# FFN up-projection: first of the seven products widened to 512 columns, with its correction half folded in through a new SBUF buffer and the last gating step deferred by a pair

A Trainium2 kernel in raw Bass, reviewed for correctness before it was run.

## The reference

~~~python
import jax, jax.numpy as jnp
from jax import lax
import numpy as np
D_MODEL = 1024
BATCH = 1
SEQ = 512
DEPTH = 2
N_MEM = 256
N_MIXERS = 2
N_GLA = (DEPTH + 1) // 2
N_CONV = DEPTH // 2
GLA_HEADS = 4
GLA_DK = 128
GLA_DV = 256
GLA_QK = GLA_HEADS * GLA_DK
GLA_V = GLA_HEADS * GLA_DV
GLA_GATE_RANK = 16
GLA_GATE_NORM = 16.0
GLA_CHUNK = 64
CONV_CH = D_MODEL
CONV_WIDTH = 31
MEM_HEADS = 4
MEM_DH = 128
MEM_W = MEM_HEADS * MEM_DH
D_FF = 2816
ALPHA = (2 * DEPTH) ** 0.25
BETA = (8 * DEPTH) ** -0.25
LN_EPS = 1e-5
RMS_EPS = 1e-6
GLA_IN = 2 * GLA_QK + 2 * GLA_V + GLA_GATE_RANK + MEM_W
GLA_OUT_IN = GLA_V + MEM_W
CONV_IN = 2 * CONV_CH + MEM_W
CONV_OUT_IN = CONV_CH + MEM_W
kernel_name = "hybrid_gla_conformer_deepnorm_memory"
def layer_norm(x, g, b):
    xf = x.astype(jnp.float32)
    mu = jnp.mean(xf, -1, keepdims=True)
    var = jnp.mean(jnp.square(xf - mu), -1, keepdims=True)
    return ((xf - mu) * lax.rsqrt(var + LN_EPS) * g + b).astype(x.dtype)
def swiglu(x, w_gu, w_down):
    a, b = jnp.split(x @ w_gu, 2, axis=-1)
    return (jax.nn.silu(a) * b) @ w_down
def mem_attention(qm, mem, w_kv):
    B, S, _ = qm.shape
    k, v = jnp.split(mem @ w_kv, 2, axis=-1)
    q = qm.reshape(B, S, MEM_HEADS, MEM_DH)
    k = k.reshape(B, -1, MEM_HEADS, MEM_DH)
    v = v.reshape(B, -1, MEM_HEADS, MEM_DH)
    s = jnp.einsum('bshd,bmhd->bhsm', q, k).astype(jnp.float32) * (MEM_DH ** -0.5)
    p = jax.nn.softmax(s, axis=-1).astype(v.dtype)
    o = jnp.einsum('bhsm,bmhd->bshd', p, v)
    return o.reshape(B, S, MEM_W)
def gla_mix(h, w_gate2, b_gate, g_onorm):
    B, S, _ = h.shape
    N, C = S // GLA_CHUNK, GLA_CHUNK
    splits = [GLA_QK, 2 * GLA_QK, 2 * GLA_QK + GLA_V, 2 * GLA_QK + 2 * GLA_V,
              2 * GLA_QK + 2 * GLA_V + GLA_GATE_RANK]
    q, k, v, r, a, qm = jnp.split(h, splits, axis=-1)
    f32 = jnp.float32
    lg = jax.nn.log_sigmoid((a @ w_gate2 + b_gate).astype(f32)) / GLA_GATE_NORM
    def chunks(t, d):
        return t.astype(f32).reshape(B, N, C, GLA_HEADS, d).transpose(1, 0, 3, 2, 4)
    qc = chunks(q, GLA_DK) * (GLA_DK ** -0.5)
    kc = chunks(k, GLA_DK)
    vc = chunks(v, GLA_DV)
    bcum = jnp.cumsum(chunks(lg, GLA_DK), axis=3)
    b_last = bcum[:, :, :, -1, :]
    qe = qc * jnp.exp(bcum)
    ke = kc * jnp.exp(-bcum)
    kd = kc * jnp.exp(b_last[:, :, :, None, :] - bcum)
    causal = jnp.tril(jnp.ones((C, C), dtype=bool))
    att = jnp.where(causal, jnp.einsum('nbhid,nbhjd->nbhij', qe, ke), 0.0)
    o_intra = jnp.einsum('nbhij,nbhje->nbhie', att, vc)
    def step(state, inp):
        qe_n, kd_n, v_n, bl_n = inp
        o = jnp.einsum('bhcd,bhde->bhce', qe_n, state)
        state = state * jnp.exp(bl_n)[..., None] + jnp.einsum('bhcd,bhce->bhde', kd_n, v_n)
        return state, o
    s0 = jnp.zeros((B, GLA_HEADS, GLA_DK, GLA_DV), f32)
    _, o_inter = lax.scan(step, s0, (qe, kd, vc, b_last))
    o = (o_intra + o_inter).transpose(1, 0, 3, 2, 4).reshape(B, S, GLA_HEADS, GLA_DV)
    o = o * lax.rsqrt(jnp.mean(jnp.square(o), -1, keepdims=True) + RMS_EPS) * g_onorm
    o = o.reshape(B, S, GLA_V) * jax.nn.silu(r.astype(f32))
    return o.astype(h.dtype), qm
def conv_mix(h, w_dw, b_dw, ln_g, ln_b):
    a, gt, qm = jnp.split(h, [CONV_CH, 2 * CONV_CH], axis=-1)
    u = a * jax.nn.sigmoid(gt)
    u = lax.conv_general_dilated(
        u, w_dw[:, None, :], window_strides=(1,), padding=[(CONV_WIDTH - 1, 0)],
        dimension_numbers=('NWC', 'WIO', 'NWC'), feature_group_count=CONV_CH) + b_dw
    u = jax.nn.silu(layer_norm(u, ln_g, ln_b))
    return u, qm
def setup_inputs(seed: int = 0) -> dict:
    key = jax.random.key(seed)
    ks = jax.random.split(key, 20)
    nrm = lambda k, shape, s: jax.random.normal(k, shape, jnp.float32) * s
    return {
        "x": nrm(ks[0], (BATCH, SEQ, D_MODEL), 1.0),
        "mem": nrm(ks[1], (BATCH, N_MEM, D_MODEL), 1.0),
        "ln_g": 1.0 + nrm(ks[2], (DEPTH, 3, D_MODEL), 0.01),
        "ln_b": nrm(ks[3], (DEPTH, 3, D_MODEL), 0.01),
        "ffn1_w_gu": nrm(ks[4], (DEPTH, D_MODEL, 2 * D_FF), D_MODEL ** -0.5),
        "ffn1_w_down": nrm(ks[5], (DEPTH, D_FF, D_MODEL), BETA * D_FF ** -0.5),
        "ffn2_w_gu": nrm(ks[6], (DEPTH, D_MODEL, 2 * D_FF), D_MODEL ** -0.5),
        "ffn2_w_down": nrm(ks[7], (DEPTH, D_FF, D_MODEL), BETA * D_FF ** -0.5),
        "mem_w_kv": nrm(ks[8], (DEPTH, D_MODEL, 2 * MEM_W), D_MODEL ** -0.5),
        "gla_w_in": nrm(ks[9], (N_GLA, D_MODEL, GLA_IN), D_MODEL ** -0.5),
        "gla_w_gate2": nrm(ks[10], (N_GLA, GLA_GATE_RANK, GLA_QK), GLA_GATE_RANK ** -0.5),
        "gla_b_gate": nrm(ks[11], (N_GLA, GLA_QK), 0.01),
        "gla_g_onorm": 1.0 + nrm(ks[12], (N_GLA, GLA_DV), 0.01),
        "gla_w_out": nrm(ks[13], (N_GLA, GLA_OUT_IN, D_MODEL), BETA * GLA_OUT_IN ** -0.5),
        "conv_w_in": nrm(ks[14], (N_CONV, D_MODEL, CONV_IN), D_MODEL ** -0.5),
        "conv_w_dw": nrm(ks[15], (N_CONV, CONV_WIDTH, CONV_CH), CONV_WIDTH ** -0.5),
        "conv_b_dw": nrm(ks[16], (N_CONV, CONV_CH), 0.01),
        "conv_ln_g": 1.0 + nrm(ks[17], (N_CONV, CONV_CH), 0.01),
        "conv_ln_b": nrm(ks[18], (N_CONV, CONV_CH), 0.01),
        "conv_w_out": nrm(ks[19], (N_CONV, CONV_OUT_IN, D_MODEL), BETA * CONV_OUT_IN ** -0.5),
    }
def reference(x, mem, ln_g, ln_b, ffn1_w_gu, ffn1_w_down, ffn2_w_gu, ffn2_w_down, mem_w_kv,
              gla_w_in, gla_w_gate2, gla_b_gate, gla_g_onorm, gla_w_out,
              conv_w_in, conv_w_dw, conv_b_dw, conv_ln_g, conv_ln_b, conv_w_out):
    for i in range(DEPTH):
        j = i // N_MIXERS
        x = layer_norm(ALPHA * x + 0.5 * swiglu(x, ffn1_w_gu[i], ffn1_w_down[i]), ln_g[i, 0], ln_b[i, 0])
        if i % N_MIXERS == 0:
            y, qm = gla_mix(x @ gla_w_in[j], gla_w_gate2[j], gla_b_gate[j], gla_g_onorm[j])
            w_out = gla_w_out[j]
        else:
            y, qm = conv_mix(x @ conv_w_in[j], conv_w_dw[j], conv_b_dw[j], conv_ln_g[j], conv_ln_b[j])
            w_out = conv_w_out[j]
        m = mem_attention(qm, mem, mem_w_kv[i])
        x = layer_norm(ALPHA * x + jnp.concatenate([y, m], axis=-1) @ w_out, ln_g[i, 1], ln_b[i, 1])
        x = layer_norm(ALPHA * x + 0.5 * swiglu(x, ffn2_w_gu[i], ffn2_w_down[i]), ln_g[i, 2], ln_b[i, 2])
    return x
_drawn_inputs = setup_inputs
def setup_inputs(seed=0):
    import zlib
    import numpy as np
    out = dict(_drawn_inputs(seed))
    spreads = {}
    factors = {'gla_w_gate2': 3.108,
     'gla_b_gate': 24.252,
     'gla_g_onorm': 55.629,
     'conv_b_dw': 8.0,
     'conv_ln_g': 53.668,
     'conv_ln_b': 54.165,
     'mem': 3.328,
     'mem_w_kv': 3.24}
    for name, (base, spread) in spreads.items():
        noise = np.random.default_rng([zlib.crc32(name.encode()), seed]).standard_normal(out[name].shape)
        drawn = base * np.exp(spread * noise) if base else spread * noise
        out[name] = __import__('jax').numpy.asarray(drawn.astype(out[name].dtype))
    for name, factor in factors.items():
        out[name] = (out[name] * factor).astype(out[name].dtype)
    return out
~~~

## The kernel before

This version passed the check below.

Parts that the change does not touch are left out, as marked.

~~~python
from contextlib import ExitStack
import concourse.bass as bass
from concourse import mybir
ALU = mybir.AluOpType
ACT = mybir.ActivationFunctionType
F32 = mybir.dt.float32
F32R = mybir.dt.float32r
I32 = mybir.dt.int32
AX_X = mybir.AxisListType.X
P = 128
SEQ = 512
D = 1024
DK = D // P
TB = SEQ // P
NMEM = 256
MB = NMEM // P
FF = 2816
FK = FF // P
HEADS = 4
DKH = 128
CHUNK = 64
NCH = SEQ // CHUNK
RANK = 16
WIDTH = 31
PAD = WIDTH - 1
DEPTH = 2
ALPHA = (2 * DEPTH) ** 0.25
LN_EPS = 1e-5
RMS_EPS = 1e-6
GATE_NORM = 16.0
MEM_SCALE = P ** -0.5
GLA_SCALE = DKH ** -0.5
OUT_K = 12
ALIGN = 112
ROW_G, ROW_B = 0, DEPTH * 3 * DK
ROW_BDW = 2 * ROW_B
ROW_CG, ROW_CB = ROW_BDW + DK, ROW_BDW + 2 * DK
ROW_GATE = ROW_BDW + 3 * DK
ROW_ONORM = ROW_GATE + HEADS
ROWS = ROW_ONORM + 2
KV_N = 0
N_FFN = FK + 16
FFN_N = [8, 70, 108, 168]
GLA_N, GLA_OUT_N = 46, 62
CONV_N, CONV_OUT_N = 146, 160
DIAG_N = CONV_N + 10
N_CHUNKS = 206
DOWN_K = [4, 4, 7, 7]
A_K, B_K = 4, 8
PE_C = 6
EARLY = 9
CONV_BLOCK = [0, 1, 2, 3, None, None, 6, 7, 4, 5]
TAP_BLOCK = [0, 2, 4]
GLU_BLOCK = [0, 1, 2, 3, 6, 7, 4, 5]
GLU_EVAC = [2, 4, 6, 8, 14, 16, 18, 20]
LATE = 3
TAPS_K = [8, 8, 7, 7]
DIAG_PAIR = [3, 5, 7]
PE_TAPS = sum(TAPS_K)
PLAIN = 2
PER_FFN = 2 * FK - 2 * PLAIN
SUMMED = FK - 2 * PLAIN
KEPT = 6
UP_BANKS = [(2, 3), (6, 7)]
DECAYED = [0, 1, 2, 3]
STATE_BANK = [(6, 0), (7, 0), (7, 256)]
LN_FFN = [0, 2, 3, 6]
LN_GLA_OUT, LN_CONV, LN_CONV_OUT = 1, 4, 5
LN_ROW = {0: 0, 1: 1, 2: 2, 3: 3, 5: 4, 6: 5}
HALVED = [6, 4, 6, 6, DK, 4, 6]
UNIT = [0, 2, 4, 6, 8, 9, 11]
HALF = SEQ // 2
def before(counts):
    return [sum(counts[:i]) for i in range(len(counts))]
Y_BASE = before(HALVED)
ACC_BASE = before([d - 1 for d in HALVED])
HALF_BASE = before([2 * (DK - d) for d in HALVED])
EVEN_BASE = before([6, 8, 6, 6, 0, 8, 6])
DOWN_BANKS = [(0, 1), (6, 7), (2, 3), ((0, 1), (6, 4))]
OUT_BANKS = [(0, 1), (2, 3), ((0, 1, 2, 3), (0, 1, 2, 3))]
FIN_BANK = [7, 6, 4, 7]
ROW_BANK = [(2, 3), (0, 1)]
LAST_ROWS = [(0, 0, 0, 4), (0, 1, 0, 4), (1, 0, 0, 4), (1, 1, 0, 2), (1, 1, 2, 2)]
def half_no(ln, h, d):
    return HALF_BASE[ln] + (DK - HALVED[ln]) * h + d - HALVED[ln]
def half_even(ln, h, d):
    first = HALVED[ln]
    return EVEN_BASE[ln] + first // 2 + (DK - first) * h + (d - first) // (1 + h) + 1
def x_base(ln, h=1):
    return DK * (UNIT[ln] + h + 1)
def tokens(ln, h):
    return slice(0, SEQ) if HALVED[ln] == DK else slice(HALF * h, HALF * h + HALF)
def blocks(ln, h):
    return range(TB) if HALVED[ln] == DK else range(2 * h, 2 * h + 2)
RES_BASE = [0, 16, 32, 48, 64, 64, 80]
RES_PER = 2
def gated_by(f, i):
    return PER_FFN * f + (2 * i if isinstance(i, int) and i < PLAIN else 4 * i - 2 * PLAIN)
def summed(f, i, g):
    return SUMMED * f - 2 * PLAIN + 2 * i + g
def build(nc, a, out):
    kv_dram = nc.dram_tensor("kv_scratch", (DEPTH, P, 2048), F32, kind="Internal").ap()
    diag_dram = nc.dram_tensor("diag_scratch", (len(TAPS_K), 2, P, 8, 2 * P), F32, kind="Internal").ap()
    lo_dram = nc.dram_tensor("lo_scratch", (EARLY, P, 8, 256), F32, kind="Internal").ap()
    with ExitStack() as ctx:
        def sem(name):
            return ctx.enter_context(nc.semaphore(name))
        def views(*specs):
            got = []
            with ExitStack() as part:
                for n, (name, shape, dt) in enumerate(specs):
                    got.append(part.enter_context(nc.sbuf_tensor(name, shape, dt)))
            return got
        def sb(name, shape, dt=F32):
            return ctx.enter_context(nc.sbuf_tensor(name, shape, dt))
        w_tap_hi = sb("w_tap_hi", [P, 2 * WIDTH], F32R)
        w_tap_lo = sb("w_tap_lo", [P, 2 * WIDTH], F32R)
        tiny = sb("tiny", [P, 72])
        prm = sb("prm", [P, ROWS])
        w_dw = sb("w_dw", [P, DK * WIDTH])
        ident = sb("ident", [P, P])
        ones = sb("ones", [P, P])
        small = sb("small", [P, 16])
        exp_last = sb("exp_last", [P, HEADS, NCH])
        align = sb("align", [P, ALIGN])
        x_both = sb("x_both", [P, 2, DK, SEQ], F32R)
        xhi, xlo = x_both[:, 0, :, :], x_both[:, 1, :, :]
        ex1_hi, ex1_lo, s12_0 = views(
            ("ex1_hi", [P, 3, 4, P], F32R), ("ex1_lo", [P, 3, 4, P], F32R), ("s12_0", [P, 2, 4, P], F32))
        u = sb("u", [P, DK, SEQ])
        raw = sb("raw", [P, 2, 8, 256])
        whi = sb("whi", [P, 2, 8, 256], F32R)
        wlo = sb("wlo", [P, 2, 8, 256], F32R)
        diag_tmp, = views(("diag_tmp", [P, 8, 2 * P], F32R))
        early_raw, early_hi, early_lo = views(
            ("early_raw", [P, 4, 256], F32), ("early_hi", [P, 4, 256], F32R), ("early_lo", [P, 4, 256], F32R))
        scratch = sb("scratch", [P, 9, SEQ])
        usum, qsum, shift, delta, rstd = (scratch[:, i, :] for i in range(5))
        sq = [scratch[:, 5, :], scratch[:, 6, :]]
        act_out = [scratch[:, 7, :], scratch[:, 8, :]]
        diag_rstd = rstd
        mean_sq, sq_mean, var, rs = tiny[:, 0:8], tiny[:, 8:12], tiny[:, 12:16], tiny[:, 16:20]
# ... lines 143 to 149 left out
        h_hi, h_lo = views(("h_hi", [P, FK, SEQ], F32R), ("h_lo", [P, FK, SEQ], F32R))
        ex0_hi, ex0_lo, t_both, hid = views(
            ("ex0_hi", [P, 3, 4, P], F32R), ("ex0_lo", [P, 3, 4, P], F32R),
            ("t_both", [P, 2, 4, 4, HALF], F32R), ("hid", [P, FK, SEQ], F32))
        t_hi, t_lo = t_both[:, 0, :, :, :], t_both[:, 1, :, :, :]
        *_, s12_1 = views(("h_hi_7", [P, FK, SEQ], F32R), ("h_7", [P, FK - 2, SEQ], F32), ("s12_1", [P, 2, 4, P], F32))
        *_, p5_copy = views(("h_hi_8", [P, FK, SEQ], F32R), ("h_8", [P, FK, SEQ], F32), ("p5_copy", [P, HALF], F32))
        qkv, mo_hi_g, mo_lo_g, qm_g, bk, ke, v_tok = views(
            ("qkv", [P, 16, SEQ], F32), ("mo_hi_g", [P, HEADS, SEQ], F32R), ("mo_lo_g", [P, HEADS, SEQ], F32R),
# ... lines 159 to 183 left out
        Z_BANK = [6, 7, 5, 4]
        def r_act(k):
            return qm_g[:, k, :] if k < 4 else r_late[:, k, :]
        R_BANK = [(2, 3), (2, 3), (2, 3), (0, 1)]
# ... lines 188 to 197 left out
        bank = [ctx.enter_context(nc.psum_tensor(f"bank{i}", [P, SEQ], F32)) for i in range(8)]
# ... lines 199 to 202 left out
        T_SUM = [(x11, x12, x11), (x12, x12, x22), (x22, x22, x11), (x21, x21, x22)]
        spare_hi, spare_lo = xhi[:, :, HALF:SEQ], xlo[:, :, HALF:SEQ]
        def a_spare(ln):
            return a_spare_g if ln == LN_GLA_OUT else a_spare_c
        def mean_at(ln):
            return bank[6][:, :] if HALVED[ln] == DK else bank[5][:, HALF:SEQ]
        rows_loaded, first_loaded, consts, gate_w_loaded = (
            sem(n) for n in ("rows_loaded", "first_loaded", "consts", "gate_w_loaded"))
# ... lines 211 to 216 left out
        kv_evac, kv_stored, kv_loaded, first_hi, first_lo = (
            sem(n) for n in ("kv_evac", "kv_stored", "kv_loaded", "first_hi", "first_lo"))
        silu_done, mul_done, h_hi_done, h_done = (
            sem(n) for n in ("silu_done", "mul_done", "h_hi_done", "h_done"))
        y_even, y_evac, res_done, u0_ready, u_acc, q_acc, sq_done = (
            sem(n) for n in ("y_even", "y_evac", "res_done", "u0_ready", "u_acc", "q_acc", "sq_done"))
# ... lines 223 to 237 left out
        lasts, q_local, q_block = sem("lasts"), sem("q_local"), sem("q_block")
        reset_done, att_clear, tap_init = sem("reset_done"), sem("att_clear"), sem("tap_init")
        rms_mm, rms_var, rms_rs, rms_diag, rms_bcast, y_scaled, y_ready, y_hi_done, y_done, gla_masks = (
            sem(n) for n in ("rms_mm", "rms_var", "rms_rs", "rms_diag", "rms_bcast", "y_scaled",
                             "y_ready", "y_hi_done", "y_done", "gla_masks"))
        diag_built, diag_stored = sem("diag_built"), sem("diag_stored")
        diag_loaded = [sem("diag_loaded0"), sem("diag_loaded1")]
        early_loaded, early_hi_done, early_done, early_stored = (
            sem(n) for n in ("early_loaded", "early_hi_done", "early_done", "early_stored"))
        conv_lo_loaded = [sem("conv_lo_loaded0"), sem("conv_lo_loaded1")]
        w_sum, ex_hi_ready, ex_lo_ready, part_mm, part_done, t_sum, t_hi_ready, t_ready = (
            sem(n) for n in ("w_sum", "ex_hi_ready", "ex_lo_ready", "part_mm", "part_done", "t_sum", "t_hi_ready", "t_ready"))
        fifth_lo = sem("fifth_lo")
        conv_evac, glu_done, taps_done, conv_pad, tap_split, cin_hi_done, cin_done = (
            sem(n) for n in ("conv_evac", "glu_done", "taps_done", "conv_pad", "tap_split",
                             "cin_hi_done", "cin_done"))
        fin_mm, fin_act, fin_dve, out_stored = (sem(n) for n in ("fin_mm", "fin_act", "fin_dve", "out_stored"))
        gain_loaded, fin_rows, rows_centred, b_hi_done = (
            sem(n) for n in ("gain_loaded", "fin_rows", "rows_centred", "b_hi_done"))
        second_loaded, second_hi, second_lo = (sem(n) for n in ("second_loaded", "second_hi", "second_lo"))
        third_hi, third_lo, fin_pool = sem("third_hi"), sem("third_lo"), sem("fin_pool")
        block = ctx.enter_context(nc.Block())
        @block.sync
        def _(sp):
            def load(n, s, src, free=None):
                if not isinstance(n, int) or n >= 2:
                    if free is None:
                        sp.wait_ge(lo_ready, n - 1)
# ... lines 266 to 268 left out
            def cols(w, c0, width=256):
                return w[:, :, bass.ds(c0, width)]
            def ffn(f):
                layer, which = divmod(f, 2)
                w_gu = a["ffn1_w_gu" if which == 0 else "ffn2_w_gu"][layer].rearrange("(k p) n -> p k n", p=P)
                w_dn = a["ffn1_w_down" if which == 0 else "ffn2_w_down"][layer].rearrange("(k p) n -> p k n", p=P)
                n0 = FFN_N[f]
                def diagonal_store(d):
                    sp.wait_ge(diag_built, d + 1)
# ... lines 278 to 288 left out
                else:
# ... lines 290 to 294 left out
                    def early_store(e):
                        to = lo_dram[bass.ds(e, 1), :, 4 * (f - 1):4 * f, :].rearrange("e p k n -> p (e k) n")
                        sp.dma_start(to, early_lo[:, :, :].bitcast(F32)).then_inc(early_stored, 16)
                    w_conv = a["conv_w_in"][0].rearrange("(k p) n -> p k n", p=P)
# ... lines 299 to 438 left out
        def _(pool):
# ... lines 440 to 476 left out
            def weight_sums(f, i, s):
                q = summed(f, i, s)
                pool.wait_ge(raw_loaded[s], 16 * (FFN_N[f] // 2 + (3 if f == 3 else 1) + i))
                if not isinstance(q, int) or q >= 2:
                    pool.wait_ge(ex_lo_ready, 2 * q - 2)
# ... lines 482 to 585 left out
        def _(act):
            def split_hi(turn, s, kc=8, width=256, late=False, used=None):
                n = 2 * turn + s
                if isinstance(n, int) and n >= N_CHUNKS:
                    return
                if not isinstance(n, int) or n >= 2:
                    act.wait_ge(w_used, n - 1 if used is None else used)
                loads = turn + 1 if not isinstance(turn, int) or n < DIAG_N else turn + 3
                if late:
                    loads = turn + 3
                elif isinstance(n, int) and CONV_N <= n < DIAG_N:
                    loads += sum(c is not None for c in CONV_BLOCK[s:n - CONV_N + 1:2])
                act.wait_ge(raw_loaded[s], 16 * loads)
                nc.scalar.copy(whi[:, s, 0:kc, 0:width], raw[:, s, 0:kc, 0:width]).then_inc(hi_ready, 1)
            def extra_hi(f, i, s):
                q = summed(f, i, s)
                act.wait_ge(w_sum, 4 * q + 4)
                nc.scalar.copy(ex_hi[s][:, 2], s4).then_inc(ex_hi_ready, 1)
                nc.scalar.copy(ex_hi[s][:, 0:2], s12[s][:, :, :, :]).then_inc(ex_hi_ready, 1)
            def next_hi(f, i, s):
                last = isinstance(i, int) and i == FK // 2 - 1
                if not isinstance(i, int) or PLAIN <= i + 1 < FK // 2:
                    act.wait_ge(w_sum, 4 * summed(f, i + 1, s) + 4)
                split_hi(FFN_N[f] // 2 + i + 1, s, DOWN_K[s] if last else 8, late=f == 3)
            def h_hi_parts(f, ks):
                for k in ks:
                    nc.scalar.copy(h_hi[:, k, :], hid[:, k, :]).then_inc(h_hi_done, 1)
            def ffn_pair(f, i):
                by_sums = not isinstance(i, int) or i >= PLAIN
                sums_next = not isinstance(i, int) or PLAIN <= i + 1 < FK // 2
                act.wait_ge(w_used, FFN_N[f] + 2 * i + 1)
                next_hi(f, i, 0)
                if not isinstance(i, int) or f + i > 0:
                    act.wait_ge(mul_done, gated_by(f, i))
                if by_sums:
                    for n, b in enumerate((0, 3, 2, 1)):
                        tok = slice(n % 2 * HALF, n % 2 * HALF + HALF)
                        nc.scalar.activation(act_out[n // 2][:, tok], bank[b][:, tok], ACT.Silu).then_inc(silu_done, 1)
                else:
                    for t in range(2):
                        nc.scalar.activation(act_out[t], bank[t][:, :], ACT.Silu).then_inc(silu_done, 1)
                if sums_next:
                    extra_hi(f, i + 1, 0)
                if isinstance(i, int) and i == FK // 2 - 1:
                    act.wait_ge(mul_done, gated_by(f, i))
                    h_hi_parts(f, range(KEPT))
                act.wait_ge(w_used, FFN_N[f] + 2 * i + 2)
                next_hi(f, i, 1)
                if sums_next:
                    extra_hi(f, i + 1, 1)
                if isinstance(i, int) and i == 0:
                    if f == 0:
                        act.wait_ge(kv_stored, 64)
                    for j, (to, _, _) in enumerate(T_SUM):
                        act.wait_ge(t_sum, 4 * f + j + 1)
                        nc.scalar.copy(t_hi[:, j], to).then_inc(t_hi_ready, 1)
                if f in (1, 2) and (not isinstance(i, int) or 0 < i <= EARLY):
                    act.wait_ge(early_loaded, 16 * (EARLY * (f - 1) + i))
                    nc.scalar.copy(early_hi[:, :, :], early_raw[:, :, :]).then_inc(early_hi_done, 1)
            def squares(ln, p):
                for t in range(2):
# ... lines 647 to 653 left out
                    nc.scalar.activation(sq[t], u[:, d, :], ACT.Square).then_inc(sq_done, 1)
            def half_squares(ln, h, ds):
                tok = tokens(ln, h)
                for d in ds:
                    act.wait_ge(y_half, half_no(ln, h, d) + 1)
                    if d - 2 < HALVED[ln]:
# ... lines 660 to 666 left out
            def spare_split_hi(f):
                n = FFN_N[f] + FK + 14
                act.wait_ge(res_done, RES_BASE[LN_FFN[f]] + RES_PER * DK)
                act.wait_ge(raw_loaded[0], 16 * (n // 2 + 1 if f < 3 else n // 2 + 3))
                nc.scalar.copy(spare_hi[:, 0:DOWN_K[2], :], raw[:, 0, 0:DOWN_K[2], :]).then_inc(hi_ready, 1)
            def down_pair(f, p):
                t0 = (FFN_N[f] + FK) // 2 + 2 * p
                if p == 3:
                    spare_split_hi(f)
                else:
# ... lines 677 to 679 left out
                    if p == 0:
                        act.wait_ge(mul_done, gated_by(f, FK // 2))
                        h_hi_parts(f, range(14, FK))
                split_hi(t0 + 1, 1, DOWN_K[3], late=f == 3)
# ... lines 684 to 827 left out
            for r in range(2):
                act.dma_start(w_gate2[RANK * r:RANK * r + RANK, :], a["gla_w_gate2"][0]).then_inc(gate_w_loaded, 16)
            def step(j, kc=8, width=256):
                act.wait_ge(w_used, GLA_N + j + 1)
                split_hi(t0 + (j + 2) // 2, j % 2, kc, width)
# ... lines 833 to 926 left out
            def conv_step(j, kc=8):
                act.wait_ge(w_used, CONV_N + j + 1)
                split_hi(t0 + (j + 2) // 2, j % 2, kc)
            def gated(j):
                n, b = GLU_EVAC.index(2 * (j + 1)), 2 * (j % 2)
                act.wait_ge(w_used, CONV_N + j + 1)
                nc.scalar.copy(conv_in[:, GLU_BLOCK[n], PAD:PAD + SEQ], bank[b][:, :]).then_inc(conv_evac, 1)
                if n >= 2:
                    act.wait_ge(glu_done, n - 1)
                nc.scalar.activation(act_out[n % 2], bank[b + 1][:, :], ACT.Sigmoid).then_inc(conv_evac, 1)
            for i in range(2):
                conv_step(2 * i)
# ... lines 939 to 1013 left out
        def _(dve):
# ... lines 1015 to 1035 left out
            def x_sums_lo(f):
                for j, (to, _, _) in enumerate(T_SUM):
                    dve.wait_ge(t_hi_ready, 4 * f + j + 1)
                    nc.vector.tensor_tensor(t_lo[:, j], to, t_hi[:, j].bitcast(F32), ALU.subtract).then_inc(t_ready, 1)
            def h_lo_parts(f, ks):
                for k in ks:
                    dve.wait_ge(h_hi_done, FK * f + k + 1)
                    nc.vector.tensor_tensor(h_lo[:, k, :], hid[:, k, :], h_hi[:, k, :].bitcast(F32), ALU.subtract).then_inc(h_done, 1)
            def plain_pair(f, i):
                if i == 0:
                    x_sums(f, (0, 1))
                else:
                    x_sums_lo(f)
                split_lo(FFN_N[f] + 2 * i + 2, 0)
                if i == 0:
                    x_sums(f, (2, 3))
                if i + 1 == PLAIN:
                    extra_lo(f, i + 1, 0)
                if f + i == 0:
                    dve.wait_ge(kv_stored, 64)
                for t in range(2):
                    dve.wait_ge(w_used, FFN_N[f] + 2 * i + 2)
                    dve.wait_ge(silu_done, gated_by(f, i) + t + 1)
                    nc.vector.tensor_tensor(hid[:, 2 * i + t, :], act_out[t], bank[UP_BANKS[i][t]][:, :], ALU.mult).then_inc(mul_done, 1)
                if i + 1 < PLAIN:
                    split_lo(FFN_N[f] + 2 * i + 3, 1)
            def combine(f, i, g, step):
                q, b = summed(f, i, g), 4 * g
                r1, r5 = bank[b][:, 0:HALF], bank[b + 1][:, HALF:SEQ]
                r6, r3 = bank[b + 2][:, 0:HALF], bank[b + 3][:, HALF:SEQ]
                dve.wait_ge(part_mm, 4 * q + step + 1)
                if step == 0:
                    nc.vector.tensor_scalar(r6, r1, -1.0, None, ALU.mult).then_inc(part_done, 1)
                elif step == 1:
                    nc.vector.tensor_copy(p5_copy[:, :], r5).then_inc(fifth_lo, 1)
                    dve.wait_ge(fifth_lo, q + 1)
                    nc.vector.tensor_tensor(p5_copy[:, :], bank[b + 1][:, 0:HALF], p5_copy[:, :], ALU.add).then_inc(part_done, 1)
                elif step == 2:
                    dve.wait_ge(part_done, 4 * q + 2)
                    nc.vector.scalar_tensor_tensor(out=r3, in0=r6, scalar=-1.0, in1=p5_copy[:, :], op0=ALU.mult,
                                                   op1=ALU.subtract).then_inc(part_done, 1)
                else:
                    nc.vector.tensor_tensor(r5, r6, p5_copy[:, :], ALU.add).then_inc(part_done, 1)
            def summed_pair(f, i):
                n, last = FFN_N[f] + 2 * i, isinstance(i, int)
                for step in range(3):
                    combine(f, i, 0, step)
                split_lo(n + 1, 1)
                combine(f, i, 0, 3)
                extra_lo(f, i, 1)
                if f in (1, 2):
                    dve.wait_ge(early_hi_done, EARLY * (f - 1) - 1 + i)
                    dve.wait_ge(early_stored, 16 * (EARLY * (f - 1) - 1 + i))
                    nc.vector.tensor_tensor(early_lo[:, :, :], early_raw[:, :, :], early_hi[:, :, :].bitcast(F32),
                                            ALU.subtract).then_inc(early_done, 1)
                for step in range(3):
                    combine(f, i, 1, step)
                split_lo(n + 2, 0, DOWN_K[0] if last else 8)
                if last:
                    h_lo_parts(f, range(2))
                combine(f, i, 1, 3)
                if last:
                    h_lo_parts(f, range(2, KEPT))
                else:
                    extra_lo(f, i + 1, 0)
                dve.wait_ge(w_used, n + 2)
                for m, b in enumerate((4, 7, 6, 5)):
                    tok = slice(m % 2 * HALF, m % 2 * HALF + HALF)
                    dve.wait_ge(silu_done, gated_by(f, i) + m + 1)
                    nc.vector.tensor_tensor(hid[:, bass.ds(2 * i + m // 2, 1), tok],
                                            act_out[m // 2][:, tok].rearrange("p (a s) -> p a s", a=1),
                                            bank[b][:, tok].rearrange("p (a s) -> p a s", a=1), ALU.mult).then_inc(mul_done, 1)
            def blk(x, d):
                return x[:, bass.ds(d, 1), :].rearrange("p a s -> p (a s)")
            def add_sum(ln, d):
                dve.wait_ge(y_evac, Y_BASE[ln] + d + 1)
                if isinstance(d, int) and d == 1:
                    dve.wait_ge(u0_ready, ln + 1)
                    nc.vector.tensor_tensor(usum, u[:, 0, :], u[:, 1, :], ALU.add).then_inc(u_acc, 1)
                else:
                    dve.wait_ge(u_acc, ACC_BASE[ln] + d - 1)
                    nc.vector.tensor_tensor(usum, usum, blk(u, d), ALU.add).then_inc(u_acc, 1)
            def add_square(ln, d, t):
                dve.wait_ge(sq_done, Y_BASE[ln] + d + 1)
                if isinstance(d, int) and d == 1:
                    nc.vector.tensor_tensor(qsum, sq[0], sq[1], ALU.add).then_inc(q_acc, 1)
                else:
# ... lines 1123 to 1139 left out
            def residual_pair(ln, p, n_used, coef, banks, between=None, scaled=()):
                for t in range(2):
                    d = 2 * p + t
                    if t == 1 and between is not None:
                        split_lo(*between)
                    if t == 1 and p:
                        add_square(ln, d - 1, 0)
                    if d not in scaled:
                        scaled_x(ln, d)
                    dve.wait_ge(res_done, RES_BASE[ln] + RES_PER * (d + 1))
# ... lines 1150 to 1290 left out
            def norm(ln, h):
                unit, tok, bs = UNIT[ln] + h, tokens(ln, h), blocks(ln, h)
                part = slice(bs[0], bs[-1] + 1)
                statistics(ln, h)
                def centre(k):
# ... lines 1296 to 1300 left out
                dve.wait_ge(mean_mm, unit + 1)
                first = 2 if ln == LN_CONV else 3
                for k in range(first):
                    centre(k)
                dve.wait_ge(rs_ready, unit + 1)
# ... lines 1306 to 1310 left out
                ahead = 5 if ln == LN_CONV else DK
                for k in range(first, ahead):
                    centre(k)
                dve.wait_ge(rstd_mm, unit + 1)
                for k in range(ahead, DK):
                    scale(k - ahead)
                    centre(k)
                for k in range(DK - ahead, DK):
                    scale(k)
                    if ln == LN_CONV and k >= 4:
                        c_low((k - 4,))
            def ffn(f):
                for i in range(PLAIN):
                    plain_pair(f, i)
                dve.wait_ge(mul_done, gated_by(f, PLAIN))
                with dve.Fori(PLAIN, FK // 2 - 1) as i:
                    summed_pair(f, i)
                summed_pair(f, FK // 2 - 1)
                residual_ffn(f, LN_FFN[f], FFN_N[f] + FK)
            def maxima(m, h):
                g = HEADS * m + h
                for j in range(2):
                    dve.wait_ge(scores_mm, 2 * g + j + 1)
                    nc.vector.tensor_reduce(row_max[:, 2 * j:2 * j + 2],
                                            bank[4 + j][:, :].rearrange("p (b m) -> p b m", b=2),
                                            AX_X, ALU.max).then_inc(max_done, 1)
                dve.wait_ge(max_done, 2 * g + 2)
                nc.vector.tensor_scalar(neg_max, row_max, -MEM_SCALE, None, ALU.mult).then_inc(neg_max_done, 1)
            def inverse(m, h):
                g = HEADS * m + h
# ... lines 1341 to 1356 left out
                if g:
                    dve.wait_ge(mo_mm, g)
                nc.vector.tensor_copy(probs_t[:, 1, :], bank[7][:, :]).then_inc(pt_evac, 1)
            def mo_lo_part(m, h):
                dve.wait_ge(mo_hi_done, HEADS * m + h + 1)
                nc.vector.tensor_tensor(mo_lo_of[m][:, h, :], bank[7][:, :], mo_hi_of[m][:, h, :].bitcast(F32),
                                        ALU.subtract).then_inc(mo_done, 1)
            def mem_low(ks):
                for k in ks:
                    dve.wait_ge(mem_hi_ready, k + 1)
                    nc.vector.tensor_tensor(mem_lo[:, k, :], bank[4 + k % 4][:, 0:NMEM], mem_hi[:, k, :].bitcast(F32),
                                            ALU.subtract).then_inc(mem_ready, 1)
            mem_low(range(4))
            for i in (0, 2):
                dve.wait_ge(first_hi, i // 2 + 1)
                nc.vector.tensor_tensor(wlo[:, 0, i:i + 2, :], raw[:, 0, i:i + 2, :], whi[:, 0, i:i + 2, :].bitcast(F32),
                                        ALU.subtract).then_inc(first_lo, 1)
            mem_low(range(4, 6))
            dve.wait_ge(hi_ready, 1)
            nc.vector.tensor_tensor(wlo[:, 0, 4:8, :], raw[:, 0, 4:8, :], whi[:, 0, 4:8, :].bitcast(F32),
                                    ALU.subtract).then_inc(lo_ready, 1)
            mem_low(range(6, 8))
            dve.wait_ge(second_hi, 1)
            nc.vector.tensor_tensor(wlo[:, 1, 0:4, :], raw[:, 1, 0:4, :], whi[:, 1, 0:4, :].bitcast(F32),
                                    ALU.subtract).then_inc(second_lo, 1)
# ... lines 1382 to 1464 left out
            def mask_att(h):
# ... lines 1466 to 1470 left out
                nc.vector.copy_predicated(att[h % 2][early, :, :], mask[early, :, :],
                                          bank[5][early, :].rearrange("p (b i) -> p b i", b=TB)).then_inc(att_evac, 1)
                nc.vector.copy_predicated(att[h % 2][late, :, late], mask[late, :, late],
                                          bank[6][late, HALF:SEQ].rearrange("p (b i) -> p b i", b=TB)).then_inc(att_evac, 1)
            mask_att(0)
            for h in range(HEADS):
# ... lines 1477 to 1525 left out
            def glu(n):
                dve.wait_ge(conv_evac, GLU_EVAC[n])
                row = conv_in[:, GLU_BLOCK[n], PAD:PAD + SEQ]
                nc.vector.tensor_tensor(row, row, act_out[n % 2], ALU.mult).then_inc(glu_done, 1)
            def cin_lo_parts():
                for t in range(2):
# ... lines 1532 to 1624 left out
        def _(pe):
# ... lines 1626 to 1711 left out
            def first_chunks(ln, n, banks0, banks1):
                if HALVED[ln] == 4:
                    pe.wait_ge(y_half, half_no(ln, 1, 5) + 1)
                for h in range(2):
# ... lines 1716 to 1722 left out
                    for k in range(DK):
                        for t, b in enumerate(banks1):
                            last = mm3_half(h, bank[b], whi[:, 1], wlo[:, 1], k, t, xhi, xlo, k, h == 0 and k == 0, k == DK - 1)
                        if h == 0 and k == (3 if len(banks1) == 2 else DK - 1):
# ... lines 1727 to 1729 left out
            def plain_pair(f, i, between=None):
                n = FFN_N[f] + 2 * i
                if i == 0 and f:
                    first_chunks((None, LN_GLA_OUT, LN_FFN[1], LN_CONV_OUT)[f], n, (0, 1), (2, 3))
                    return
                if i:
                    pe.wait_ge(silu_done, gated_by(f, i))
                chunk(n, 0, (0, 1), 0 if i == 0 else None)
                if between is not None:
                    between()
                chunk(n + 1, 1, UP_BANKS[i])
            def product(to, w_hi, w_lo, hi, lo, start=False):
                for k in range(4):
                    nc.tensor.matmul(to, w_hi[:, k], hi[:, k], start=(start and k == 0), stop=False, skip_group_check=True)
                    nc.tensor.matmul(to, w_hi[:, k], lo[:, k], start=False, stop=False, skip_group_check=True)
                    last = nc.tensor.matmul(to, w_lo[:, k], hi[:, k], start=False, stop=(k == 3), skip_group_check=True)
                return last
            def wide_product(b, w_hi, w_lo, both, start):
                for k in range(4):
                    nc.tensor.matmul(bank[b][:, :], w_hi[:, k], both[:, :, k], start=(start and k == 0), stop=False,
                                     skip_group_check=True)
                    last = nc.tensor.matmul(bank[b][:, 0:HALF], w_lo[:, k], both[:, 0, k], start=False, stop=(k == 3),
                                            skip_group_check=True)
                return last
            def seven_products(f, i, g):
                q, b = summed(f, i, g), 4 * g
                r1 = bank[b][:, 0:HALF]
                r6, r3 = bank[b + 2][:, 0:HALF], bank[b + 3][:, HALF:SEQ]
                def weight(rows, cols):
                    return whi[:, g, rows, cols], wlo[:, g, rows, cols]
                def weight_sum(j):
                    return ex_hi[g][:, j], ex_lo[g][:, j]
                def x(rows, tok):
                    return xhi[:, rows, tok], xlo[:, rows, tok]
                def x_sum(j):
                    return t_hi[:, j], t_lo[:, j]
                top, low, left, right = slice(0, 4), slice(4, 8), slice(0, P), slice(P, 2 * P)
                early, late = slice(0, HALF), slice(HALF, SEQ)
                pe.wait_ge(mul_done if g else silu_done, gated_by(f, i))
                pe.wait_ge(lo_ready, FFN_N[f] + 2 * i + g + 1)
                product(r1, *weight(top, left), *x(top, early), True).then_inc(part_mm, 1)
                pe.wait_ge(ex_lo_ready, 2 * q + 2)
                wide_product(b + 1, *weight_sum(0), t_both[:, :, 0, :, :], True).then_inc(part_mm, 1)
                pe.wait_ge(part_done, 4 * q + 1)
                product(r6, *weight_sum(1), *x_sum(2)).then_inc(part_mm, 1)
                product(r1, *weight(low, left), *x(low, early))
                pe.wait_ge(part_done, 4 * q + 3)
                product(r6, *weight(top, right), *x_sum(1)).then_inc(part_mm, 1)
                product(r3, *weight_sum(2), *x(low, late))
                pe.wait_ge(part_done, 4 * q + 4)
                product(r6, *weight(low, right), *x_sum(3)).then_inc(w_used, 1)
            def down_pair(f, p):
                ln, n = LN_FFN[f], FFN_N[f] + FK + 4 * p
                k0 = 0
                for c, kc in enumerate(DOWN_K):
                    pe.wait_ge(lo_ready, n + c + 1)
                    if p == 0:
                        pe.wait_ge(h_done, FK * f + k0 + kc)
                    if c == 0 and p == 0:
                        pe.wait_ge(silu_done, PER_FFN * (f + 1))
                    elif c == 0 and p == 1:
                        pe.wait_ge(mul_done, PER_FFN * (f + 1))
                    for t in range(2):
                        for k in range(k0, k0 + kc):
# ... lines 1794 to 1800 left out
            def down_halves(f):
                ln, n = LN_FFN[f], FFN_N[f] + FK + 12
                def whole(c):
                    k0 = sum(DOWN_K[:c])
# ... lines 1805 to 2021 left out
            def values(j):
# ... lines 2023 to 2031 left out
                last.then_inc(w_used, 1)
            def gates_of_r(first, count):
                for i in range(first, first + count):
                    j, k = divmod(i, DK)
# ... lines 2036 to 2253 left out
_INS = ["x", "mem", "ln_g", "ln_b", "ffn1_w_gu", "ffn1_w_down", "ffn2_w_gu", "ffn2_w_down", "mem_w_kv",
        "gla_w_in", "gla_w_gate2", "gla_b_gate", "gla_g_onorm", "gla_w_out",
        "conv_w_in", "conv_w_dw", "conv_b_dw", "conv_ln_g", "conv_ln_b", "conv_w_out"]
def kernel(**inputs):
# ... lines 2258 to 2263 left out
    for name in _INS:
        x = _np.ascontiguousarray(inputs[name])
        arrays[f"in_{name}_dram"] = x
        aps[name] = nc.dram_tensor(f"in_{name}_dram", x.shape, _mybir.dt.from_np(x.dtype), kind="ExternalInput").ap()
    out = nc.dram_tensor("out_0_dram", (1, SEQ, D), _mybir.dt.float32, kind="ExternalOutput").ap()
# ... lines 2269 to 2272 left out
~~~

## The change

In the seven-product FFN up-projection, the two parts that build `r1` now run as `wide_product`: one high-weight pass covers the high and low halves of `x_both` together in 512 columns. This replaces two 256-column passes. The correction left in the upper half of bank `4 * g` is subtracted along with `r1` when `r6` is seeded. Later it is copied by the scalar engine into `first_copy` and added to `r1` by the vector engine. The gating multiply of a pair moves into the next pair, after that pair's first combine, so that the vector engine releases the tensor engine sooner.

~~~diff
--- before.py
+++ after.py
@@ -30,9 +30,9 @@
 GATE_NORM = 16.0
 MEM_SCALE = P ** -0.5
 GLA_SCALE = DKH ** -0.5
 OUT_K = 12
-ALIGN = 112
+ALIGN = 48
 ROW_G, ROW_B = 0, DEPTH * 3 * DK
 ROW_BDW = 2 * ROW_B
 ROW_CG, ROW_CB = ROW_BDW + DK, ROW_BDW + 2 * DK
 ROW_GATE = ROW_BDW + 3 * DK
@@ -121,8 +121,9 @@
         ident = sb("ident", [P, P])
         ones = sb("ones", [P, P])
         small = sb("small", [P, 16])
         exp_last = sb("exp_last", [P, HEADS, NCH])
+        first_copy = sb("first_copy", [P, HALF])
         align = sb("align", [P, ALIGN])
         x_both = sb("x_both", [P, 2, DK, SEQ], F32R)
         xhi, xlo = x_both[:, 0, :, :], x_both[:, 1, :, :]
         ex1_hi, ex1_lo, s12_0 = views(
@@ -246,9 +247,10 @@
             sem(n) for n in ("early_loaded", "early_hi_done", "early_done", "early_stored"))
         conv_lo_loaded = [sem("conv_lo_loaded0"), sem("conv_lo_loaded1")]
         w_sum, ex_hi_ready, ex_lo_ready, part_mm, part_done, t_sum, t_hi_ready, t_ready = (
             sem(n) for n in ("w_sum", "ex_hi_ready", "ex_lo_ready", "part_mm", "part_done", "t_sum", "t_hi_ready", "t_ready"))
-        fifth_lo = sem("fifth_lo")
+        fifth_lo, top_lo, first_mm, first_lo_out, first_done = (
+            sem(n) for n in ("fifth_lo", "top_lo", "first_mm", "first_lo_out", "first_done"))
         conv_evac, glu_done, taps_done, conv_pad, tap_split, cin_hi_done, cin_done = (
             sem(n) for n in ("conv_evac", "glu_done", "taps_done", "conv_pad", "tap_split",
                              "cin_hi_done", "cin_done"))
         fin_mm, fin_act, fin_dve, out_stored = (sem(n) for n in ("fin_mm", "fin_act", "fin_dve", "out_stored"))
@@ -609,16 +611,23 @@
                 split_hi(FFN_N[f] // 2 + i + 1, s, DOWN_K[s] if last else 8, late=f == 3)
             def h_hi_parts(f, ks):
                 for k in ks:
                     nc.scalar.copy(h_hi[:, k, :], hid[:, k, :]).then_inc(h_hi_done, 1)
+            def first_rest(f, i, g):
+                act.wait_ge(first_done, summed(f, i, g) + 1)
+                act.wait_ge(first_mm, summed(f, i, g) + 1)
+                nc.scalar.copy(first_copy[:, :], bank[4 * g][:, HALF:SEQ]).then_inc(first_lo_out, 1)
             def ffn_pair(f, i):
                 by_sums = not isinstance(i, int) or i >= PLAIN
+                if by_sums:
+                    first_rest(f, i, 0)
                 sums_next = not isinstance(i, int) or PLAIN <= i + 1 < FK // 2
                 act.wait_ge(w_used, FFN_N[f] + 2 * i + 1)
                 next_hi(f, i, 0)
                 if not isinstance(i, int) or f + i > 0:
                     act.wait_ge(mul_done, gated_by(f, i))
                 if by_sums:
+                    act.wait_ge(first_done, summed(f, i, 0) + 2)
                     for n, b in enumerate((0, 3, 2, 1)):
                         tok = slice(n % 2 * HALF, n % 2 * HALF + HALF)
                         nc.scalar.activation(act_out[n // 2][:, tok], bank[b][:, tok], ACT.Silu).then_inc(silu_done, 1)
                 else:
@@ -628,8 +637,10 @@
                     extra_hi(f, i + 1, 0)
                 if isinstance(i, int) and i == FK // 2 - 1:
                     act.wait_ge(mul_done, gated_by(f, i))
                     h_hi_parts(f, range(KEPT))
+                if by_sums:
+                    first_rest(f, i, 1)
                 act.wait_ge(w_used, FFN_N[f] + 2 * i + 2)
                 next_hi(f, i, 1)
                 if sums_next:
                     extra_hi(f, i + 1, 1)
@@ -1064,10 +1075,14 @@
                 r1, r5 = bank[b][:, 0:HALF], bank[b + 1][:, HALF:SEQ]
                 r6, r3 = bank[b + 2][:, 0:HALF], bank[b + 3][:, HALF:SEQ]
                 dve.wait_ge(part_mm, 4 * q + step + 1)
                 if step == 0:
-                    nc.vector.tensor_scalar(r6, r1, -1.0, None, ALU.mult).then_inc(part_done, 1)
+                    nc.vector.tensor_copy(p5_copy[:, :], bank[b][:, HALF:SEQ]).then_inc(top_lo, 1)
+                    dve.wait_ge(top_lo, q + 1)
+                    nc.vector.scalar_tensor_tensor(out=r6, in0=r1, scalar=-1.0, in1=p5_copy[:, :], op0=ALU.mult,
+                                                   op1=ALU.subtract).then_inc(part_done, 1)
                 elif step == 1:
+                    dve.wait_ge(part_done, 4 * q + 1)
                     nc.vector.tensor_copy(p5_copy[:, :], r5).then_inc(fifth_lo, 1)
                     dve.wait_ge(fifth_lo, q + 1)
                     nc.vector.tensor_tensor(p5_copy[:, :], bank[b + 1][:, 0:HALF], p5_copy[:, :], ALU.add).then_inc(part_done, 1)
                 elif step == 2:
@@ -1075,12 +1090,25 @@
                     nc.vector.scalar_tensor_tensor(out=r3, in0=r6, scalar=-1.0, in1=p5_copy[:, :], op0=ALU.mult,
                                                    op1=ALU.subtract).then_inc(part_done, 1)
                 else:
                     nc.vector.tensor_tensor(r5, r6, p5_copy[:, :], ALU.add).then_inc(part_done, 1)
-            def summed_pair(f, i):
-                n, last = FFN_N[f] + 2 * i, isinstance(i, int)
-                for step in range(3):
-                    combine(f, i, 0, step)
+                    dve.wait_ge(first_lo_out, q + 1)
+                    nc.vector.tensor_tensor(r1, r1, first_copy[:, :], ALU.add).then_inc(first_done, 1)
+            def gated(f, i):
+                dve.wait_ge(w_used, FFN_N[f] + 2 * i + 2)
+                for m, b in enumerate((4, 7, 6, 5)):
+                    tok = slice(m % 2 * HALF, m % 2 * HALF + HALF)
+                    dve.wait_ge(silu_done, gated_by(f, i) + m + 1)
+                    nc.vector.tensor_tensor(hid[:, bass.ds(2 * i + m // 2, 1), tok],
+                                            act_out[m // 2][:, tok].rearrange("p (a s) -> p a s", a=1),
+                                            bank[b][:, tok].rearrange("p (a s) -> p a s", a=1), ALU.mult).then_inc(mul_done, 1)
+            def summed_pair(f, i, first=False, last=False):
+                n = FFN_N[f] + 2 * i
+                combine(f, i, 0, 0)
+                if not first:
+                    gated(f, i - 1)
+                combine(f, i, 0, 1)
+                combine(f, i, 0, 2)
                 split_lo(n + 1, 1)
                 combine(f, i, 0, 3)
                 extra_lo(f, i, 1)
                 if f in (1, 2):
@@ -1097,15 +1125,10 @@
                 if last:
                     h_lo_parts(f, range(2, KEPT))
                 else:
                     extra_lo(f, i + 1, 0)
-                dve.wait_ge(w_used, n + 2)
-                for m, b in enumerate((4, 7, 6, 5)):
-                    tok = slice(m % 2 * HALF, m % 2 * HALF + HALF)
-                    dve.wait_ge(silu_done, gated_by(f, i) + m + 1)
-                    nc.vector.tensor_tensor(hid[:, bass.ds(2 * i + m // 2, 1), tok],
-                                            act_out[m // 2][:, tok].rearrange("p (a s) -> p a s", a=1),
-                                            bank[b][:, tok].rearrange("p (a s) -> p a s", a=1), ALU.mult).then_inc(mul_done, 1)
+                if last:
+                    gated(f, i)
             def blk(x, d):
                 return x[:, bass.ds(d, 1), :].rearrange("p a s -> p (a s)")
             def add_sum(ln, d):
                 dve.wait_ge(y_evac, Y_BASE[ln] + d + 1)
@@ -1322,11 +1345,12 @@
             def ffn(f):
                 for i in range(PLAIN):
                     plain_pair(f, i)
                 dve.wait_ge(mul_done, gated_by(f, PLAIN))
-                with dve.Fori(PLAIN, FK // 2 - 1) as i:
+                summed_pair(f, PLAIN, first=True)
+                with dve.Fori(PLAIN + 1, FK // 2 - 1) as i:
                     summed_pair(f, i)
-                summed_pair(f, FK // 2 - 1)
+                summed_pair(f, FK // 2 - 1, last=True)
                 residual_ffn(f, LN_FFN[f], FFN_N[f] + FK)
             def maxima(m, h):
                 g = HEADS * m + h
                 for j in range(2):
@@ -1365,8 +1389,9 @@
                 for k in ks:
                     dve.wait_ge(mem_hi_ready, k + 1)
                     nc.vector.tensor_tensor(mem_lo[:, k, :], bank[4 + k % 4][:, 0:NMEM], mem_hi[:, k, :].bitcast(F32),
                                             ALU.subtract).then_inc(mem_ready, 1)
+            nc.vector.memset(first_copy[:, :], 0.0).then_inc(first_done, 1)
             mem_low(range(4))
             for i in (0, 2):
                 dve.wait_ge(first_hi, i // 2 + 1)
                 nc.vector.tensor_tensor(wlo[:, 0, i:i + 2, :], raw[:, 0, i:i + 2, :], whi[:, 0, i:i + 2, :].bitcast(F32),
@@ -1752,9 +1777,8 @@
                                             skip_group_check=True)
                 return last
             def seven_products(f, i, g):
                 q, b = summed(f, i, g), 4 * g
-                r1 = bank[b][:, 0:HALF]
                 r6, r3 = bank[b + 2][:, 0:HALF], bank[b + 3][:, HALF:SEQ]
                 def weight(rows, cols):
                     return whi[:, g, rows, cols], wlo[:, g, rows, cols]
                 def weight_sum(j):
@@ -1766,14 +1790,14 @@
                 top, low, left, right = slice(0, 4), slice(4, 8), slice(0, P), slice(P, 2 * P)
                 early, late = slice(0, HALF), slice(HALF, SEQ)
                 pe.wait_ge(mul_done if g else silu_done, gated_by(f, i))
                 pe.wait_ge(lo_ready, FFN_N[f] + 2 * i + g + 1)
-                product(r1, *weight(top, left), *x(top, early), True).then_inc(part_mm, 1)
+                wide_product(b, *weight(top, left), x_both[:, :, top, early], True).then_inc(part_mm, 1)
                 pe.wait_ge(ex_lo_ready, 2 * q + 2)
                 wide_product(b + 1, *weight_sum(0), t_both[:, :, 0, :, :], True).then_inc(part_mm, 1)
                 pe.wait_ge(part_done, 4 * q + 1)
                 product(r6, *weight_sum(1), *x_sum(2)).then_inc(part_mm, 1)
-                product(r1, *weight(low, left), *x(low, early))
+                wide_product(b, *weight(low, left), x_both[:, :, low, early], False).then_inc(first_mm, 1)
                 pe.wait_ge(part_done, 4 * q + 3)
                 product(r6, *weight(top, right), *x_sum(1)).then_inc(part_mm, 1)
                 product(r3, *weight_sum(2), *x(low, late))
                 pe.wait_ge(part_done, 4 * q + 4)
~~~

## The check

The check is the build for the chip, then a run in the instruction-level simulator with its race detector on. The run must end, and the outputs must be finite and agree with the reference within bounds. The ways it can end:

A. it passes
B. a data race: two accesses to the same memory (SBUF, PSUM or DRAM) that nothing orders, a PSUM bank conflict among them
C. a semaphore race: a wait that different increments can meet, or an increment or clear that is not ordered with a wait and can change what the wait sees
D. deadlock or hang: instructions wait on each other for ever, whether the build finds the cycle, the simulator stops, or the run times out
E. NaN or inf turns up in an output or on the way
F. wrong values: finite, but they differ from the reference by more than the check allows
G. a read of memory that was never written or still holds another tile's data, or an access out of bounds
H. the build refuses the kernel: no space, an operand or instruction that the hardware rules do not allow, or a check of the builder such as low-precision accumulation
I. the chip stops the program with an error

## The review, before the run

**Arithmetic and PSUM bits.** The first `wide_product` on bank b starts with a 512-column `start=True` matmul, so every column is set. The second one, with `start=False`, therefore accumulates in both halves. Step 0 seeds `r6 = -r1 - p5_copy`, which is minus the whole first product. `first_copy` is taken after `first_mm`, so it holds both corrections. Operand shapes match the existing `t_both` use. Safe.

**Bank b, PE against DVE.** Step 0 reads both halves of the bank before `part_done` 4q+1. PE waits for that value before its second write to the bank. Safe.

**`first_copy`.** The memset brings `first_done` to 1, and each q adds 1. ACT waits for q+1 before it overwrites the buffer. DVE waits for `first_lo_out` q+1 before it reads. The values for q = 0..71 agree over all four FFNs. The ACT copy and the DVE add on bank b are ordered by `first_lo_out`. Safe.

**`p5_copy`.** `top_lo` orders the copy before its use. The new `dve.wait_ge(part_done, 4 * q + 1)` orders the overwrite. The previous pair's step 3 reaches step 0 through `part_done` 4q, PE and `part_mm` 4q+1. Safe.

**Trips and deadlock.** Pair 2 is peeled, the loop runs i = 3..9, and pair 10 is last. Pairs 2..9 are gated one pair late and pair 10 at its end, so `mul_done` still gains 40 per FFN. ACT's `first_rest(f, i, 0)` needs only combine (i,0,0) and the previous pair's add. `first_rest(f, i, 1)` comes after the `h_hi_parts` that DVE needs. No cycle found.

**`act_out` and banks 4–7 under late gating.** ACT's silu and PE's g=1 products both wait for `mul_done` at `gated_by(f, i)`. Safe.

**Space.** `first_copy` costs 1024 bytes and `ALIGN` returns 256. The net is 768 bytes per partition in a tight layout, with some allocations not shown.

**`r1` after the new add.** Its final value is now written by DVE: `nc.vector.tensor_tensor(r1, r1, first_copy[:, :], ALU.add).then_inc(first_done, 1)`. For g=0 the reader is ACT, which waits for `first_done` q+2. For g=1 the reader is DVE itself, in `gated`, at `bank[4][:, 0:HALF]`. `gated` waits only for `w_used` and `silu_done`.

- `w_used` n+2: PE had waited for `part_done` 4q+4, which is the `r5` add issued before the `r1` add.
- `silu_done`: those silus read banks 0–3, and ACT issues them before `first_rest(f, i, 1)`, so they precede the add.

In pairs 2..9 the next pair's step 0 comes between. It waits for `top_lo` from a DVE copy issued after the add, and in-order completion then covers the add.

In pair 10 nothing does. With f=0, q is 17: the add raises `first_done` to 19. `h_lo_parts(f, range(2, KEPT))` then issues four subtracts whose `h_hi_done` waits ACT met before `first_rest(f, 10, 1)`. Then `gated(f, 10)` reads bank 4. No wait for 19, nor for any DVE increment after the add, stands between the write and the read.

The Trainium skill's "VectorE: DVE Perf Modes" page says the pipeline drain does not make a same-engine read-after-write safe. It also reports that one intervening op hid the stale read on silicon, so the values would likely come out right. A detector that follows semaphores would still report the pair. This kernel's own `fifth_lo` and `part_done` self-waits suggest that such ordering is demanded. The missing line would be `dve.wait_ge(first_done, summed(f, i, 1) + 2)` in `gated`.

**Least trust:** the read of bank 4 in `gated` for the last pair, right after the DVE add into `r1`.

Chances: A 18%, B 70%, C 2%, D 3%, E 1%, F 2%, G 1%, H 3%, I 0%.

Forecast: B.

## The result

The version failed with a data race.

~~~text
RaceCondition: Single-core race (core 0)
READ(bank4) without proper synchronization with prior op WRITE(bank4) which is DVE instruction #252, but this READ is only synchronized with DVE instructions through #251.
Prior Instruction I-3807 : DVE TensorTensor wait:S[first_lo_out]>=18 out=[dt.float32@bank4_set:[[512, 128], [1, 256]]] in=[dt.float32@bank4_set:[[512, 128], [1, 256]], dt.float32@first_copy_set:[[256, 128], [1, 256]]] op=AluOpType.add  update:S[first_done]++1
Current Instruction I-3818 : DVE TensorTensor wait:S[silu_done]>=37 out=[dt.float32@hid_set+10240:[[11264, 128], [1, 256]]] in=[dt.float32@scratch_set+3584:[[4608, 128], [1, 256]], dt.float32@bank4_set:[[512, 128], [1, 256]]] op=AluOpType.mult  update:S[mul_done]++1
~~~

## The repair

A later version passed the same check. Against the failing version:

~~~diff
--- before.py
+++ after.py
@@ -1089,18 +1089,19 @@
                     dve.wait_ge(part_done, 4 * q + 2)
                     nc.vector.scalar_tensor_tensor(out=r3, in0=r6, scalar=-1.0, in1=p5_copy[:, :], op0=ALU.mult,
                                                    op1=ALU.subtract).then_inc(part_done, 1)
                 else:
                     nc.vector.tensor_tensor(r5, r6, p5_copy[:, :], ALU.add).then_inc(part_done, 1)
                     dve.wait_ge(first_lo_out, q + 1)
                     nc.vector.tensor_tensor(r1, r1, first_copy[:, :], ALU.add).then_inc(first_done, 1)
             def gated(f, i):
                 dve.wait_ge(w_used, FFN_N[f] + 2 * i + 2)
+                dve.wait_ge(first_done, summed(f, i, 1) + 2)
                 for m, b in enumerate((4, 7, 6, 5)):
                     tok = slice(m % 2 * HALF, m % 2 * HALF + HALF)
                     dve.wait_ge(silu_done, gated_by(f, i) + m + 1)
                     nc.vector.tensor_tensor(hid[:, bass.ds(2 * i + m // 2, 1), tok],
                                             act_out[m // 2][:, tok].rearrange("p (a s) -> p a s", a=1),
                                             bank[b][:, tok].rearrange("p (a s) -> p a s", a=1), ALU.mult).then_inc(mul_done, 1)
             def summed_pair(f, i, first=False, last=False):
                 n = FFN_N[f] + 2 * i
                 combine(f, i, 0, 0)
~~~

## Why

**The fault.** The change made DVE the last writer of `r1`, through a new line in `combine`, step 3:

`nc.vector.tensor_tensor(r1, r1, first_copy[:, :], ALU.add).then_inc(first_done, 1)`

For g = 1, `r1` is `bank[4][:, 0:HALF]`. Its reader is DVE itself, in `gated`, at m = 0 with b = 4. In the failing version `gated` waits only for `w_used` and `silu_done`, and neither follows that add.

**Locating the pair.** The prior instruction waits for `first_lo_out` 18. That is q + 1 with q = 17, and `summed(0, 10, 1)` = 0 − 4 + 20 + 1 = 17. The reading instruction waits for `silu_done` 37. That is `gated_by(0, 10)` + 0 + 1, with `gated_by(0, 10)` = 40 − 4 = 36. Its output offset 10240 is row 20 of `hid` (20 × 512), which is row 2 × 10. So both belong to pair 10 of the first FFN, the `last=True` call.

**Why nothing orders them.**
- `w_used`: PE raises it after waiting for `part_done` 4q + 4 = 72. The `r5` add raises that value, and it stands just before the `r1` add. This fits the tool's "only synchronized with DVE instructions through #251", with the `r1` add as #252.
- `silu_done`: ACT computes these silus from banks 0 to 3 before it reaches `first_rest(f, i, 1)`. The add waits for that copy, so the silus cannot follow the add.
- The four subtracts of `h_lo_parts(f, range(2, KEPT))` stand between the two. Their `h_hi_done` increments come from copies that ACT also issues before `first_rest(f, i, 1)`.

Before the change PE wrote `r1` last, so `w_used` covered the read.

Pairs 2 to 9 have the same read, but the next pair's step 0 comes first. Its `dve.wait_ge(top_lo, q + 1)` waits for a DVE copy issued after the add. That accounts for the report falling on pair 10.

**The repair.** Its one line is `dve.wait_ge(first_done, summed(f, i, 1) + 2)` in `gated`. The memset gives `first_done` one increment and every add gives one more, so the add of number q brings it to q + 2. For the reported pair that is 19, which only the add for q = 17 can complete. The wait holds the read until the write is finished, so it cures the fault rather than silencing the check. It closes no cycle: the add is earlier in DVE's own program, and its only new dependency is ACT's copy.

For pairs 2 to 9 the wait repeats an order that `top_lo` already gave. The repair contains no other line.

**Not settled.** The report names one pair in FFN 0. That pair 10 of FFNs 1 to 3 would be reported too follows from the code (not run). Whether the failing version's numbers were wrong is not shown either.

## On a chip

The Trainium skill's "VectorE: DVE Perf Modes" page says the pipeline drain does not make a same-engine read-after-write safe without a semaphore, so the missing order is real. The same page measured that one intervening DVE op removed the stale read, and four subtracts stand between this write and this read. Wrong data is therefore unlikely at this place, though nothing shown guarantees it.

## The review in hindsight

The forecast was right and named the exact pair of instructions. The deciding step was to ask who now writes the final value of `r1`, and then to test each wait of its reader against that writer: "`gated` waits only for `w_used` and `silu_done`". It traced `w_used` back to `part_done` 4q+4 and saw that this value comes from the `r5` add, one instruction too early. The tool's "through #251" against "#252" says the same.

It then separated the trips. In pairs 2 to 9 the `top_lo` wait lies between, and in pair 10 nothing does. That explains a report on q = 17 and not on the first summed pair. The line it proposed is the line of the repair.

No real flaw appears in the argument that led to the forecast.

## What to carry to other kernels

When a change gives a buffer a new last writer, go to every reader and check that one of its waits can be met only after that new write, or, for a reader on the writer's own engine, that an explicit drain stands between the two. A wait that followed the old writer may now end one instruction too early. On DVE, program order alone does not count as that order: here the checker refused two DVE instructions with four others between them. Where work is deferred across loop trips, check the peeled last trip on its own, because a wait that orders the others by accident may be absent there.
